# Transformer layer: windowed and grid attention, gated convolutional feed-forward, RMS norms

A Trainium2 kernel in Tile, and a series of changes to it. Each change is traced through the code, then its result is given.

The kernel norms the input, projects it tile by tile into queries, keys and values, runs a windowed rotary attention and a grid attention, and adds the output projection to the residual. A gated feed-forward with a three-tap convolution follows, computed from seven block products, then a down projection and a final norm. Most matmul operands are split into a high and a low F32R part, and `block` sums three products of them in PSUM. PE follows the code order under `tc.manual_schedule`, while `pin`, `behind` and priorities steer the scalar, vector and DMA work. Tile derives the semaphores from reads and writes, and tags with fixed slot counts bound the live tiles.

## The inputs

The reference program's inputs, by name, type and shape:

~~~text
x: float32 [1, 1024, 1024]
norm_mix: float32 [1, 1024]
w_in: float32 [1, 1024, 2304]
sink: float32 [1, 8]
rpb: float32 [1, 8, 15, 31]
norm_a: float32 [1, 512]
norm_b: float32 [1, 512]
w_out: float32 [1, 1024, 1024]
norm_ffn: float32 [1, 1024]
w_gate: float32 [1, 1024, 2816]
w_up: float32 [1, 1024, 2816]
conv_w: float32 [1, 3, 2816]
conv_b: float32 [1, 2816]
w_down: float32 [1, 2816, 1024]
norm_final: float32 [1024]
~~~

## The kernel

This version passes the check below. Parts that the changes do not touch are left out, as marked.

~~~python
from contextlib import ExitStack
import concourse.bass as bass
import concourse.tile as tile
from concourse import mybir
F32 = mybir.dt.float32
F32R = mybir.dt.float32r
AF = mybir.ActivationFunctionType
ALU = mybir.AluOpType
PSUM = bass.MemoryType.PSUM
D, S, HD = 1024, 1024, 64
KT = D // 128
NB = S // 128
HALF = 512
ROT = 16
DFF = 2816
FT = DFF // 128
GROUP = 4
EPS = 1e-6
MASKED = 1e30
LAG, LATE, SOON = 3, 9, 1
KEYS = 12
FILL0, FILL1 = 22, 14
RATES = [41, 50, 22, 22, 23, 22, 13, 19, 17, 15]
SPARE = (3, 6)
AHEAD = 4
GRID_AHEAD = 6
EVA = (1, 3, 5, 8)
WARM = 8
REST = 11
W2 = 64
ROWS, GW, KH, KW = 16, 64, 8, 16
RPB_W = 2 * KW - 1
RPB_LEN = RPB_W * (2 * ROWS - 1)
RAW_LEN = RPB_W * (ROWS - 1) + 24
C_NMIX, C_NFFN, C_NFIN, C_NA, C_NB, C_CW, C_CB, C_SINK = 0, 8, 16, 24, 28, 32, 98, 120
C_END = 128
K_ID, K_MA, K_MB, K_SCALE, K_END = 0, 128, 512, 1152, 1153
def hybrid_layer(tc, xT, w_first, w_in, w_out, w_gate, w_up, w_down, small, sink, rpb, consts, rope, out):
    nc = tc.nc
    with ExitStack() as ctx:
        pool = lambda name, bufs, **kw: ctx.enter_context(tc.tile_pool(name=name, bufs=bufs, **kw))
# ... lines 42 to 45 left out
        inner = lambda name, bufs: attention_pools.enter_context(tc.tile_pool(name=name, bufs=bufs))
# ... lines 47 to 51 left out
        def big(name, tag, dt=F32):
            return lpool.tile([128, S], dt, name=name, tag=tag, bufs=slots[tag])
        def tmp(name, dt=F32, n=S):
            return tpool.tile([128, n], dt, name=name, tag="t", padded_shape=[128, S + 16])
        def bank(name, tag):
            return psum.tile([128, HALF], F32, name=name, tag=tag)
# ... lines 58 to 64 left out
        par = cpool.tile([128, C_END], F32, name="par")
        xts = [big("xt", "op") for _ in range(KT)]
        def load_x(k, part=slice(0, S), queue=nc.sync):
            pin(queue.dma_start(xts[k][:, part], xT[k, :, part]))
        FIRST = [slice(0, 1), slice(1, 2), slice(2, 4), slice(4, 6), slice(6, 8)]
        flat = lambda t, n: t[:, 0:n * 384].rearrange("p (k c) -> p k c", c=384)
        raws = [wpool.tile([128, HALF], F32, name="raw", tag="raw", bufs=2) for _ in range(2)]
        raws = [flat(t[:, :], 1) for t in raws] + [flat(big("r", "op")[:, :], 2) for _ in range(3)]
        his, los = ([wpool.tile([128, HALF], F32R, name=n, tag=n)[:, 0:384] for _ in range(3)] for n in ("whi", "wlo"))
# ... lines 74 to 96 left out
        load_x(7)
        pin(nc.sync.dma_start(par[:, KT:C_SINK], small[:, KT:C_SINK]))
        cst = cpool.tile([128, K_END], F32, name="cst", padded_shape=[128, K_END + 31])
        ident = cst[:, K_ID:K_ID + 128]
        ctx.enter_context(tc.manual_schedule(engines={mybir.EngineType.PE}))
        share = lpool.tile([128, 128], F32, name="share", tag="rstd", bufs=slots["rstd"], padded_shape=[128, S])
        nc.gpsimd.memset(share, 1.0 / D)
        ones = cpool.tile([128, 128], F32R, name="ones")
        eps = cpool.tile([128, 1], F32, name="eps")
        nc.gpsimd.memset(eps, EPS)
        warm = cpool.tile([128, 1], F32, name="warm")
        pin(nc.scalar.activation(warm, eps, AF.Ln))
        pin(nc.scalar.activation(ones, share, AF.Copy))
        warm_ps = psum.tile([128, HALF], F32, name="warm_ps", tag="pt")
        for _ in range(WARM):
            nc.tensor.matmul(warm_ps[:, 0:128], share, share, start=True, stop=True)
        mark = {}
        def behind(*names):
            stack = ExitStack()
            for n in names:
                stack.enter_context(tc.issue_after(mark[n].ins))
            return stack
        def fetch_w(src):
            raw = wpool.tile([128, 4, 128], F32, name="raw", tag="raw", bufs=2)
            nc.sync.dma_start(raw, src)
            return raw
        def halve_w(raw, held=False):
            hi, lo = (wpool.tile([128, 4, 128], F32R, name=n, tag=n) for n in ("whi", "wlo"))
# ... lines 125 to 128 left out
        def load_w(src):
            return halve_w(fetch_w(src), True)
        def block(ps, w, x, h, first, last):
            nc.tensor.matmul(ps, w[0], mv(x[0][:, tsl(h)]), start=first, stop=False)
            nc.tensor.matmul(ps, w[0], mv(x[1][:, tsl(h)]), start=False, stop=False)
            nc.tensor.matmul(ps, w[1], mv(x[0][:, tsl(h)]), start=False, stop=last)
        def product(ps, ws, xs, h):
            for i, (w, x) in enumerate(zip(ws, xs, strict=True)):
                block(ps, w, x, h, i == 0, i == len(ws) - 1)
                yield
        def squares(tiles, engine):
            acc = None
            for t in tiles:
                s2 = tmp("sq")
                for h in range(2):
                    nc.scalar.activation(s2[:, tsl(h)], t[:, tsl(h)], AF.Square)
                    if acc is not None:
                        engine.tensor_tensor(s2[:, tsl(h)], s2[:, tsl(h)], acc[:, tsl(h)], op=ALU.add)
                acc = s2
            return acc
        def add_up(v, sq, tag):
            n = v.shape[-1]
            ps = bank("ss", tag)
            for c in range(n):
                nc.tensor.transpose(ps[:, c * 128:(c + 1) * 128], sq[:, c * 128:(c + 1) * 128], ident)
            return nc.vector.tensor_reduce(v, ps[:, 0:n * 128].rearrange("p (c w) -> p c w", w=128), axis=mybir.AxisListType.X, op=ALU.add)
        def inverse_root(v, dim):
            return nc.scalar.activation(v, v, AF.Sqrt, bias=eps, scale=1.0 / dim), nc.vector.reciprocal(v, v)
        def inverse_narrow(sqs, dim, tag, n=4):
            ps = bank("ss", tag)
            v = cpool.tile([128, n], F32, name="v4", tag="v4", bufs=4, padded_shape=[128, 4])
            if len(sqs) == 1:
                for c in range(n):
                    nc.tensor.transpose(ps[:, c * 128:(c + 1) * 128], sqs[0][:, c * 128:(c + 1) * 128], ident)
                with tc.high_priority(offset=500):
                    nc.vector.tensor_reduce(v, ps[:, 0:n * 128].rearrange("p (c w) -> p c w", w=128), axis=mybir.AxisListType.X, op=ALU.add)
                    mark["narrow root"] = nc.scalar.activation(v, v, AF.Sqrt, bias=eps, scale=1.0 / dim)
            else:
                for i, sq in enumerate(sqs):
                    for c in range(n):
                        nc.tensor.matmul(ps[:, c:c + 1], sq[:, c * 128:(c + 1) * 128], f32(ones[:, 0:1]), start=c == 0 and i == 0,
                                         stop=i == len(sqs) - 1, skip_group_check=True)
                with tc.high_priority(offset=500):
                    nc.scalar.activation(v[:, 0:n], ps[:, 0:n], AF.Sqrt, bias=eps, scale=float(D) / dim)
            with tc.high_priority(offset=500):
                mark["narrow"] = nc.vector.reciprocal(v[:, 0:n], v[:, 0:n])
            return v
        def halve_sum(sq, t):
            n = sq.shape[-1]
            hi, lo = t[:, 0:n], t[:, n:2 * n]
            return (hi, lo), [nc.scalar.activation(hi, sq, AF.Copy), nc.vector.tensor_tensor(lo, sq, f32(hi), op=ALU.subtract)]
        def wide_root(root, parts, dim, tag):
            n = root.shape[-1]
            ps = bank("sw", tag)[:, 0:n]
            for i, x in enumerate(parts):
                nc.tensor.matmul(ps, ones, mv(x), start=i == 0, stop=i == 1)
            return [nc.scalar.activation(sv(root), pv(ps), AF.Ln, bias=eps, scale=float(D) / dim),
                    nc.scalar.activation(root, root, AF.Exp, scale=-0.5)]
        def widen(v, tag, n=4):
            wide = bank("sw", tag)
            for c in range(n):
                nc.tensor.transpose(wide[:, c * 128:(c + 1) * 128], v[:, c:c + 1].to_broadcast([128, 128]), ident)
            return wide
        def evacuate(t, ps, h, grid):
            if not grid:
                mark["copied"] = nc.vector.tensor_tensor(sv(t[:, tsl(h)]), pv(ps[:, :]), sv(rstd1[:, tsl(h)]), op=ALU.mult)
            else:
                o = t[:, :].rearrange("p (b r s c) -> p r s b c", r=ROWS // 2, s=2, c=8)[:, 4 * h:4 * h + 4]
# ... lines 197 to 199 left out
        folded = []
        def rotate(t, n, order=()):
            m = slice(0, n)
            f, u = folded[0]
# ... lines 204 to 259 left out
        later = []
        def split_v(t, halves, then=None):
            v = [big("v", "op", F32R) for _ in halves]
            def group(g, tag="pt"):
                ps = bank("vt", tag)
                for c in range(4):
# ... lines 266 to 285 left out
        def turn(m, t):
            if m == 3:
                va[0], va[1] = split_v(t, (0, 1))
            else:
                rotate(t, 128, ["back"] * (m in (1, 2)))
# ... lines 291 to 322 left out
        def pair_tile(spare=False):
            pairs[0] += 1
            if spare and pairs[0] % 7 in SPARE:
                return lpool.tile([128, 2, 386], F32, name="p", tag="mix", bufs=slots["mix"], padded_shape=[128, 2, 512])
            return apool.tile([128, 2, 386], F32, name="p", tag="p", bufs=5, padded_shape=[128, 2, 392])
        deferred = []
        def exponentials(*order):
            while deferred:
                with tc.high_priority(offset=50):
                    deferred.pop(0)(*order)
        def softmax(st, j, ps, n, bias, nsink=None):
# ... lines 334 to 336 left out
            with tc.high_priority(offset=50):
                nm = spool.tile([128, 1], F32, name="nm")
                if j == 0:
                    st["sm"], st["n"] = spool.tile([128, 2], F32, name="sm"), [n, n]
# ... lines 341 to 347 left out
                widths = list(st["n"])
                def finish(*order):
                    with behind(*order):
                        nc.scalar.activation(p[:, j, 0:e], p[:, j, 0:e], AF.Exp, bias=nm, scale=-1.0, accum_out=sm[:, j:j + 1])
# ... lines 352 to 358 left out
        def split_pt(ps, n):
            ph = apool.tile([128, HALF], F32R, name="ph", tag="ph")
            pl = apool.tile([128, HALF], F32R, name="pl", tag="pl")
# ... lines 362 to 365 left out
        def unit_window(g, b):
# ... lines 367 to 370 left out
            def q_step(j):
                def go():
                    if j % 2 == 0:
                        st["p"] = pair_tile(True)
                    ps, _ = scores(qa[g, j // 2][j % 2], ka[g], b)
                    softmax(st, j % 2, ps, n, mask, nsink[:, 4 * g + j - j % 2:4 * g + j - j % 2 + 2])
                    ps4[j] = st["p"][:, j % 2, :]
                return go
            def t_step(i):
                def go():
                    if i == 0:
                        st["o"] = bank("o", "o")
                    pt = bank("pt", "pt")
                    for j in range(4):
                        nc.tensor.transpose(pt[:, j * 128:(j + 1) * 128], ps4[j][:, i * 128:(i + 1) * 128], ident)
                    ph, pl = split_pt(pt, HALF)
                    exponentials("high")
                    def v_step():
                        o, v = st["o"], va[g]
                        nc.tensor.matmul(o, v[:, cs[i], :], mv(ph[:, :]), start=i == 0, stop=False)
                        nc.tensor.matmul(o, v[:, cs[i], :], mv(pl[:, :]), start=False, stop=i == len(cs) - 1)
                        if i == len(cs) - 1:
                            leave()
                    return v_step
                return go
            def leave():
                ot = apool.tile([128, 2, 128], F32, name="ot", tag="ot", bufs=1, padded_shape=[128, 4, 128])
# ... lines 398 to 407 left out
        def bias_tiles(h):
            raw = apool.tile([128, RAW_LEN], F32, name="rr", tag="rr", bufs=1)
            src = bass.AP(tensor=rpb.tensor, offset=rpb.offset + h * RPB_LEN, ap=[[RPB_W, ROWS], [1, 8], [1, RAW_LEN]])
            nc.sync.dma_start(raw, src)
            x = apool.tile([128, 5, 128], F32, name="xb", tag="xb")
# ... lines 413 to 423 left out
        def units_grid(h):
# ... lines 425 to 428 left out
            def q_step(b):
                def go():
                    if b == 0:
                        bias_of[h] = bias_of.pop(h, None) or bias_tiles(h)
                    if b == 4 and h < 7:
                        bias_of[h + 1] = bias_tiles(h + 1)
                    x = bias_of[h]
                    if b % 2 == 0:
                        st["p"] = pair_tile()
                    sel = slice(2, 5, 2) if b == 0 else slice(0, 3, 2) if b == NB - 1 else slice(1, 4)
                    ps, n = scores(qb[h], kb[h], b)
                    softmax(st, b % 2, ps, n, x[:, sel, :] if n == 256 else w2(x[:, sel, :].rearrange("p c w -> p (c w)")))
                    ps4[b] = st["p"][:, b % 2, :]
                return go
            def t_step(c):
                def go():
                    if c == 0:
                        st["o"] = [bank("o", "o") for _ in range(2)]
                    bs = near(c)
                    pt = bank("pt", "pt")
                    for i, b in enumerate(bs):
                        at = near(b).index(c) * 128
                        nc.tensor.transpose(pt[:, i * 128:(i + 1) * 128], ps4[b][:, at:at + 128], ident)
                    ph, pl = split_pt(pt, 128 * len(bs))
                    def v_step():
                        for half in range(2):
                            inb = [b for b in bs if b // 4 == half]
                            if not inb:
                                continue
                            lo, hi = (inb[0] - bs[0]) * 128, (inb[-1] - bs[0] + 1) * 128
                            dst = st["o"][half][:, (inb[0] % 4) * 128:(inb[-1] % 4 + 1) * 128]
                            final = c == (4 if half == 0 else NB - 1)
                            nc.tensor.matmul(dst, vb[h][:, c, :], mv(ph[:, lo:hi]), start=not st["begun"][half], stop=False, skip_group_check=True)
                            nc.tensor.matmul(dst, vb[h][:, c, :], mv(pl[:, lo:hi]), start=False, stop=final, skip_group_check=True)
                            st["begun"][half] = True
                            if final:
                                leave(half)
                    return v_step
                return go
            def leave(half):
# ... lines 469 to 471 left out
                ot = apool.tile([128, HALF], F32, name="ot", tag="ot", bufs=1)
                w = lambda ap: ap.rearrange("p (b r c s) -> p b s r c", s=2, r=ROWS // 2, c=8)
                o = st["o"][half]
                nc.scalar.activation(ot[me], o[other], AF.Copy)
                dst = mix[i][me, :].rearrange("p (s r b c) -> p b s r c", s=2, b=NB, c=8)[:, 4 * half:4 * half + 4]
                nc.vector.tensor_tensor(dst, w(o[me, :]), w(ot[me, :]), op=ALU.add)
            chunks = [[0], [1, 2], [3, 4], [5, 6, 7]]
            return [([q_step(2 * i), q_step(2 * i + 1)], [t_step(c) for c in chunks[i]]) for i in range(4)]
        done = set()
        mg, h1, norm = [None] * 8, [None] * KT, {"halves": 0}
        class Project:
            def __init__(self, m):
                self.m, self.grid = m, m >= 6
            def load(self):
                raw, self.raw = (fetch_w(w_in[self.m - 3, :, k:k + 4, :]) for k in (0, 4))
                self.w = halve_w(raw)
            def load_rest(self):
                self.w += halve_w(self.raw, self.m == 17)
            def run(self):
                self.t = tmp("t")
                if self.m < 17:
                    for h in range(2):
                        ps = bank("pj", "pj")
                        yield from product(ps, self.w, xg, h)
                        with tc.high_priority(offset=500), behind(*["low"] * (self.m == 3 and h == 1)):
                            evacuate(self.t, ps, h, self.grid)
                else:
                    ps = [bank("pj", "pj") for _ in range(2)]
                    order = [(k, h) for k in range(KT - 2) for h in range(2)] + [(k, h) for h in range(2) for k in (KT - 2, KT - 1)]
                    parts = []
                    for k, h in order:
                        block(ps[h], self.w[k], xg[k], h, k == 0, k == KT - 1)
                        if k == KT - 1:
                            with tc.high_priority(offset=500):
                                evacuate(self.t, ps[h], h, self.grid)
                        yield
                        if parts:
                            split_part(*parts.pop(0))
                        if h and k % 2:
                            i = k // 2
                            mg[i] = big("mgh", "xg", F32R), big("mgl", "xg", F32R)
                            split_part(i, 0)
                            parts.append((i, 1))
                    for part in parts:
                        split_part(*part)
# ... lines 517 to 526 left out
            def __init__(self, d):
                self.d, self.w = d, None
            def load(self):
                self.raw = fetch_w(w_out[self.d, :, 0:4, :])
                if self.d:
                    self.load_rest()
# ... lines 533 to 535 left out
            def run(self):
                d = self.d
                h1[d] = big("h1", "mix" if d < 4 else "op")
                xt = tmp("xr")
                with behind(*["stacked"] * (d > 0)):
                    nc.sync.dma_start(xt, xT[d])
                for h in range(2):
                    ps = bank("pj", "pj")
                    yield from product(ps, self.w, mg[0:4], h)
                    with tc.high_priority(offset=500):
                        nc.vector.tensor_tensor(sv(h1[d][:, tsl(h)]), pv(ps[:, :]), sv(xt[:, tsl(h)]), op=ALU.add)
# ... lines 547 to 550 left out
        jobs = [Project(m) for m in range(3, 18)] + [OutA(d) for d in range(KT)]
        def split_x(k, part=slice(0, S)):
            g, src = col(C_NMIX + k), xts[k][:, part]
            hi, lo = (t[:, part] for t in xg[k])
            pin(nc.scalar.activation(hi, src, AF.Copy, scale=g))
            pin(nc.vector.scalar_tensor_tensor(lo, src, g, f32(hi), op0=ALU.mult, op1=ALU.subtract))
# ... lines 557 to 564 left out
        def split_first_w(k, queue=nc.scalar):
            raw = hi_first_w(k, queue)
            pin(nc.vector.tensor_tensor(los[k], raw, f32(his[k]), op=ALU.subtract))
            for p in first:
                w = slice(128 * p.m, 128 * p.m + 128)
                p.w.append((his[k][:, w], los[k][:, w]))
        def add_square(t, acc):
            s2 = tmp("sq")
            pin(nc.scalar.activation(s2, t, AF.Square))
            if acc is not None:
                mark["squares"] = nc.vector.tensor_tensor(s2, s2, acc, op=ALU.add)
                pin(mark["squares"])
            return s2
        for p in first:
            p.w = []
        for k in range(KT):
# ... lines 581 to 585 left out
        for h in range(2):
            split_x(1, tsl(h))
        acc = add_square(xts[0], None)
        for k in range(2, KT):
            split_first_w(k)
            split_x(k)
            acc = add_square(xts[k - 1], acc)
        acc = add_square(xts[KT - 1], acc)
        pin(nc.sync.dma_start(cst, consts))
        pin(nc.sync.dma_start(par[:, C_SINK:C_END], sink.partition_broadcast(128)))
        nsink = cpool.tile([128, 8], F32, name="nsink")
        pin(nc.vector.tensor_scalar(nsink, par[:, C_SINK:C_END], -1.0, None, op0=ALU.mult))
        quarters = lambda t: t[:, :].rearrange("p (a s w) -> p a s w", a=4, s=2)
        turns = quarters(big("turns", "mix"))
        rc, rs = turns[:, 0], turns[:, 1]
        pin(nc.sync.dma_start(turns[:, 0:2], rope))
        t = quarters(big("f", "mix"))
        folded += [(t[:, 0], t[:, 1]), (t[:, 2], t[:, 3]), (turns[:, 2], turns[:, 3])]
        vs1 = [cpool.tile([128, 4], F32, name="v4", tag="v4", bufs=4) for _ in range(2)]
        def sums_of_squares():
            for i in range(2):
                pin(add_up(vs1[i], acc[:, tsl(i)], "pt"))
            for v in vs1:
                root, mark["root"] = inverse_root(v, D)
                pin(root)
                pin(mark["root"])
        banks = [[bank(tag, tag) for _ in range(2)] for tag in ("pj", "o", "s")]
        TAIL = 2
        for part in range(3):
            for p, ps in zip(first, banks):
                w, x = p.w[0], xg[0]
                nc.tensor.matmul(ps[0], w[part == 1], mv(x[part == 2][:, tsl(0)]), start=part == 0, stop=False)
        for k in range(KT - TAIL):
            for h in range(k == 0, 2):
                for p, ps in zip(first, banks):
                    block(ps[h], p.w[k], xg[k], h, k == 0, False)
        rstd1 = big("rstd1", "rstd")
        for p, ps in zip(first, banks):
            for h in range(2):
                for k in range(KT - TAIL, KT):
                    block(ps[h], p.w[k], xg[k], h, False, k == KT - 1)
                    if p is first[0] and h == 1 and k == KT - TAIL:
                        sums_of_squares()
                if p is first[1] and h == 0:
                    for i in range(2):
                        mark["spread"] = nc.scalar.activation(rstd1[:, tsl(i)], widen(vs1[i], "pt"), AF.Copy)
                        pin(mark["spread"])
        first[0].t, first[1].t, third.t = tmp("t"), tmp("t"), big("t", "mix")
        with behind("squares"):
            jobs[0].load()
        jobs[0].load_rest()
        for p, ps in zip(first, banks):
            for h in range(2):
                evacuate(p.t, ps[h], h, False)
        for p in first:
            with tc.high_priority(offset=400), behind(*["turned"] * p.m):
                turn(p.m, p.t)
        with tc.high_priority(offset=400), behind("spread"):
            nc.scalar.activation(warm, eps, AF.Exp)
        live = {"op": 0}
        needs = lambda m: 4 if m == 0 else 2 if m < 6 or m % 3 == 0 else 3
        waiting = []
        def make_stacks(job):
            with tc.high_priority(offset=400):
                stacks(job.m, job.t)
            done.add(job.m)
        def settle(age):
            for item in list(later):
                item[0] -= 1
                if item[0] <= 0:
                    later.remove(item)
                    item[1]()
            while waiting and (len(waiting) > 1 or age >= (LATE if waiting[0].m == 3 else SOON if waiting[0].m >= 16 else LAG)):
                m = waiting[0].m
                if live["op"] + needs(m) > slots["op"] or m in (6, 9, 12, 15) and age % 8 not in (3, 4):
                    break
                live["op"] += needs(m)
                with behind(*["stack", "low"] * (m == 3)):
                    waiting.pop(0).post()
        aux = {}
        def second_k():
            ka[1] = split_k(first[0].t, 64)
        def rest():
            for i, job in enumerate(jobs):
                if i + 1 < len(jobs):
                    with behind(*[["spread", "root"], ["stack"]][i] if i < 2 else []):
                        jobs[i + 1].load()
                for n, _ in enumerate(job.run()):
                    yield True
                    if i == 0:
                        if n == 8:
                            with behind("copied"):
                                for p in first[:2]:
                                    make_stacks(p)
                        continue
# ... lines 681 to 690 left out
                if isinstance(job, Project):
                    waiting.append(job)
                while len(waiting) > 2:
                    settle(0)
                    if len(waiting) > 2:
                        yield False
        def square_a():
            norm["sq"] = squares(mix[0:4], nc.vector)
        def narrow_a():
            h = norm["halves"]
            norm["halves"] += 1
            with tc.high_priority(offset=500):
                if h == 0:
                    norm["v"] = cpool.tile([128, 8], F32, name="v8")
                add_up(norm["v"][:, 4 * h:4 * h + 4], norm["sq"][:, tsl(h)], "pj")
                if h == 1:
                    inverse_root(norm["v"], 512)
        def wide_a(h):
            def go():
                if h == 0:
                    live["op"] += 1
                    norm["a"] = big("rstda", "op")
                with tc.high_priority(offset=500):
                    nc.scalar.activation(norm["a"][:, tsl(h)], widen(norm["v"][:, 4 * h:4 * h + 4], "pj"), AF.Copy)
            return go
        def normed_a(i, h):
            return lambda: nc.vector.scalar_tensor_tensor(
                mix[i][:, tsl(h)], mix[i][:, tsl(h)], col(C_NA + i), norm["a"][:, tsl(h)], op0=ALU.mult, op1=ALU.mult)
        aux[11, 8], aux[12, 2], aux[12, 5], aux[12, 11], aux[12, 13] = square_a, narrow_a, narrow_a, wide_a(0), wide_a(1)
        for i in range(8):
            aux[13, 1 + i + i // 2] = normed_a(*divmod(i, 2))
        aux[1, KEYS] = second_k
        filler = rest()
        live["op"] = sum(needs(m) for m in range(3))
        def fill(n):
            while n > 0 and next(filler, False):
                n -= 1
        units = []
# ... lines 729 to 746 left out
        def q_until(u, limit):
            nonlocal qpos
            res = []
            while qpos < len(queue_q) and queue_q[qpos][0] <= u and len(res) < limit:
                res.append(queue_q[qpos])
                qpos += 1
            return res
        def run_q(items):
            nonlocal debt
            for u, s in items:
                while any(m not in done for m in flat[u][2]):
                    assert next(filler)
                    debt -= 1
                s()
                if u >= 16 and u % 4 == 3 and s is flat[u][0][-1]:
                    live["op"] -= 3
        sums = {}
        def square_b(u):
            if u == 40:
                sums["b"] = big("sqb", "op")
                for h in range(2):
                    nc.scalar.activation(sums["b"][:, tsl(h)], mix[4][:, tsl(h)], AF.Square)
                return
            s2 = tmp("sq")
            for h in range(2):
                nc.scalar.activation(s2[:, tsl(h)], mix[5 if u == 42 else 6][:, tsl(h)], AF.Square)
                with behind("rest"):
                    nc.vector.tensor_tensor(sums["b"][:, tsl(h)], sums["b"][:, tsl(h)], s2[:, tsl(h)], op=ALU.add)
        pend = None
        for i, item in enumerate(q_until(1, 4 + AHEAD)):
            run_q([item])
            fill(i % 2 + 1)
        fill(FILL1 - 12)
        for u in range(len(flat)):
            q, t, need, kind = flat[u]
            events = []
            if kind == 0:
# ... lines 784 to 789 left out
            else:
                rate = []
                for ts in t:
                    mine = q_until(len(flat) - 1, 1 if events or u > 16 else GRID_AHEAD - 3)
                    events += [("t", ts)] + [("q", item) for item in mine] + [("v", None)]
                    rate += [RATES[2 + (u - 16) // 4] / 8 / (2 + len(mine))] * (2 + len(mine))
            if u in (40, 42, 44):
                square_b(u)
            for (what, e), per in zip(events, rate, strict=True):
                if what == "t":
                    nxt = e()
                elif what == "v":
                    if pend is not None:
                        pend()
                    pend = nxt
# ... lines 805 to 807 left out
                due = max(0, int(debt))
                fill(due)
                debt -= due
            live["op"] -= 7 if u in (7, 15) else 1 if u >= 16 and u % 4 == 3 else 0
        with tc.high_priority(offset=500), behind("high"):
            nc.scalar.activation(warm, eps, AF.Sqrt)
        fill(2)
        pend()
        last = tmp("sq")
        with tc.high_priority(offset=500):
            for h in range(2):
                nc.scalar.activation(last[:, tsl(h)], mix[7][:, tsl(h)], AF.Square)
                nc.vector.tensor_tensor(last[:, tsl(h)], last[:, tsl(h)], sums["b"][:, tsl(h)], op=ALU.add)
        def load_wo(d, early):
            raw = wpool.tile([128, 4, 128], F32, name="raw", tag="raw", bufs=2) if early else half_raw()
# ... lines 823 to 849 left out
        spilled = [dram.tile([128, S], F32, name="h1d", tag=f"h1d{d}") for d in range(KT)]
        half = lambda name: fpool.tile([128, HALF], F32, name=name, tag="tt", bufs=6)
        def split_w(src, n):
            pad = [128, 4, 128]
            hi = fpool.tile([128, n, 128], F32R, name="whi", tag="wh", bufs=9, padded_shape=pad)
            lo = fpool.tile([128, n, 128], F32R, name="wlo", tag="wl", bufs=9, padded_shape=pad)
# ... lines 856 to 858 left out
        def load_raw(src, n):
            raw = fpool.tile([128, n, 128], F32, name="raw", tag="raw", bufs=3, padded_shape=[128, KT, 128])
# ... lines 861 to 863 left out
        def half_raw():
            if not free:
                raw = fpool.tile([128, KT, 128], F32, name="raw", tag="raw", bufs=3)
                free.extend([raw[:, 0:4], raw[:, 4:8]])
            return free.pop(0)
        def load_half(src):
            t = half_raw()
            nc.sync.dma_start(t, src)
            return t
        def group(ps, ws, xs, first, last):
            for i, (w, x) in enumerate(zip(ws, xs, strict=True)):
                x = [mv(y) for y in x]
# ... lines 876 to 884 left out
        B, W = {}, {}
# ... lines 886 to 904 left out
        HEAD = 4
        FH = FT // 2
        FO = [f for k in range(FH) for f in (k, k + FH)]
# ... lines 908 to 910 left out
        wsum = [fpool.tile([128, 4, 128], F32, name="ws", tag="tt", bufs=6) for _ in range(HEAD)]
# ... lines 912 to 950 left out
        class Weights:
            def __init__(self, f):
                self.f = f
                self.steps = [self.load, self.w11, self.w12, self.s1, self.s2, self.s4, self.s3, self.a22]
            def put(self, name, src):
                W[self.f, name] = split_w(src, 4)
            def load(self):
                self.g, self.u = load_raw(w_gate[self.f], KT), load_raw(w_up[self.f], KT)
# ... lines 959 to 962 left out
            def s1(self):
                self.t = fpool.tile([128, 4, 128], F32, name="ws", tag="tt", bufs=6)
# ... lines 965 to 972 left out
            def s3(self):
                s = fpool.tile([128, 4, 128], F32, name="ws", tag="tt", bufs=6)
                nc.vector.tensor_tensor(s, self.g[:, 0:4], self.u[:, 0:4], op=ALU.subtract)
                self.put("s3", s)
            def a22(self):
                self.put("22", self.u[:, 4:8])
            def step(self, n=1):
                for _ in range(n):
                    if self.steps:
                        self.steps.pop(0)()
        class Gated:
            def __init__(self, f, x="s", y="o", z="pj"):
                self.f, self.tags = f, (x, y, z)
            def take(self, name, k, weights, b, first):
                if first:
                    setattr(self, name, bank(name, self.tags[k]))
                ps = getattr(self, name)
                group(ps, W[self.f, weights], B[b], first, True)
                return ps
            def p1(self):
                ps = self.take("x", 0, "11", (1, 1), True)
                self.gs = big("gs", "mix")
                with tc.high_priority(offset=500):
                    mark["opened"] = copy_bank(self.gs[:, 0:HALF], ps)
# ... lines 997 to 999 left out
            def p5(self):
                self.c = big("c", "op")
                copy_bank(self.c[:, HALF:S], self.take("y", 1, "s1", "t1", True))
# ... lines 1003 to 1006 left out
            def p3(self):
                join(self.gs[:, HALF:S], self.take("y", 1, "s4", (2, 2), False), self.gs[:, HALF:S])
            def conv(self):
                f, gs = self.f, self.gs
                cw = lambda i: col(C_CW + 3 * f + i)
                self.cv = cv = big("cv", "op")
                nc.scalar.activation(cv, gs, AF.Identity, bias=col(C_CB + f), scale=cw(1))
                nc.vector.scalar_tensor_tensor(cv[:, 1:S], gs[:, 0:S - 1], cw(0), cv[:, 1:S], op0=ALU.mult, op1=ALU.add)
                nc.vector.scalar_tensor_tensor(cv[:, 0:S - 1], gs[:, 1:S], cw(2), cv[:, 0:S - 1], op0=ALU.mult, op1=ALU.add)
                if self.f != FO[HEAD - 1]:
                    self.smooth()
            def smooth(self):
                nc.scalar.activation(self.cv, self.cv, AF.Silu)
            def p7(self):
                join(self.c[:, HALF:S], self.take("x", 0, "s3", "t3", False), self.c[:, HALF:S])
            def p4(self):
                self.ps = self.take("x", 0, "22", "t4", False)
                if self.f != FO[HEAD - 1]:
                    self.gate()
            def gate(self):
                ps, u = self.ps, self.c
                join(u[:, 0:HALF], ps, self.cv[:, 0:HALF], ALU.mult)
                nc.vector.tensor_tensor(u[:, HALF:S], u[:, HALF:S], self.cv[:, HALF:S], op=ALU.mult)
                k = self.f % FH
                if self.f < FH:
                    first_of[k] = u
                    sub(u[:, HALF:S], u[:, HALF:S], u[:, 0:HALF])
                    names = ("11", k), ("t1", k)
                else:
                    names = ("21", k), ("22", k)
                if self.f in FO[:HEAD]:
                    to_keep.append(lambda: keep(u, *names))
                else:
                    keep(u, *names)
        FH = FT // 2
        X, first_of, to_keep = {}, {}, []
        def keep(t, *names):
            d = dram.tile([128, HALF * len(names)], F32, name="x", tag="x" + "_".join(f"{n}{k}" for n, k in names))
            nc.scalar.dma_start(d, t)
            for i, name in enumerate(names):
                X[name] = d[:, i * HALF:(i + 1) * HALF]
        def sums(unit):
            k = unit.f % FH
            a, b = first_of.pop(k), unit.c
# ... lines 1051 to 1097 left out
        for k in K1:
            B["t4"].append(operand(at(k, 1), "mix" if k else "rstd"))
        for i, u in enumerate(units):
            u.p7()
            head_weights(i, "22")
        w_next = Weights(FO[HEAD])
        for i, u in enumerate(units):
            u.p4()
            w_next.step((2, 2, 1, 0)[i])
            if i < 2:
                units[i + 2].conv()
        NP = KT // 2
        PARTS = [(0, 4), (4, 4), (8, 3)]
        PRODUCTS = [("11", "11"), ("12", "21"), ("s1", "t1"), ("s2", "t2"), ("s4", "22"), ("s3", "t3"), ("22", "t4")]
        order = []
        for p in range(len(PRODUCTS)):
            if p == 0:
# ... lines 1115 to 1130 left out
        def down_weights(p, j, c):
# ... lines 1132 to 1134 left out
            if name[0] == "s":
# ... lines 1136 to 1141 left out
                if name == "s3":
                    src = fpool.tile([128, 4, 128], F32, name="ws", tag="tt", bufs=6)[:, 0:n]
# ... lines 1144 to 1147 left out
        def x_load(p, k):
            t = big("xd", "xg" if counts[0] % (2 * FH) < 16 else "op", F32R)
            counts[0] += 1
            tc.keep_in_program_order(nc.sync.dma_start(f32(t[:, HALF:S]), X[PRODUCTS[p][1], k]))
            xraw[p, k] = t
        def x_split(p, k):
            t = xraw.pop((p, k))
            hi, lo = t[:, 0:HALF], t[:, HALF:S]
            nc.scalar.activation(hi, f32(lo), AF.Copy)
            nc.vector.tensor_tensor(lo, f32(lo), f32(hi), op=ALU.subtract)
            xs[p, k] = hi, lo
# ... lines 1159 to 1164 left out
        loaded, made = [0], [0]
        def prepare(loads, weights):
            while loaded[0] < min(loads, len(order)):
                down_raw(*order[loaded[0]])
                loaded[0] += 1
            while made[0] < min(weights, len(order)):
                down_weights(*order[made[0]])
                made[0] += 1
        pend, owed = None, [units[1], units[3]]
        for i, f in enumerate(FO[HEAD:]):
            u = Gated(f)
            last_one = i + 1 == FT - HEAD
            more = lambda n=1: w_next.step(n) if w_next else None
            if i:
                w_next.step(9)
                w_next = None if last_one else Weights(FO[HEAD + i + 1])
                more()
                u.p1()
                more()
            else:
                u.p1()
                with behind("opened"):
                    units[3].smooth()
                    units[3].gate()
                    w_next.step(9)
                w_next = Weights(FO[HEAD + 1])
                more(2)
            u.p5()
            if pend:
                pend.p4()
                if pend.f >= FH:
                    sums(pend)
            if last_one:
                prepare(2, 0)
            more()
            u.p6()
# ... lines 1201 to 1210 left out
            more()
            if last_one:
                for k in range(4, 6):
                    x_load(0, k)
                u.p7()
            u.p3()
            u.conv()
            if last_one:
                prepare(3, 0)
                with behind("joined"):
                    prepare(3, 1)
            more()
            if not last_one:
                u.p7()
            else:
                with behind("joined"):
                    for k in range(4):
                        x_split(0, k)
                prepare(4, 0)
                with behind("joined"):
                    prepare(4, 2)
                for k in range(6, FH):
                    x_load(0, k)
            more()
            pend = u
        pend.p4()
        sums(pend)
        res = [big("h1", "mix") for _ in range(KT)]
        def residual(d, h):
            tc.keep_in_program_order(nc.sync.dma_start(res[d][:, tsl(h)], spilled[d][:, tsl(h)]))
        with behind("joined"):
            for k in range(4, FH):
                x_split(0, k)
        sq, todo, vs = {}, [], {}
        whole, quarters = slice(0, HALF), (slice(0, HALF // 2), slice(HALF // 2, HALF))
        at_res = lambda d, h, cols: res[d][:, h * HALF + cols.start:h * HALF + cols.stop]
        def add(d, h, ps, cols=whole):
            x = at_res(d, h, cols)
            nc.vector.tensor_tensor(sv(x), pv(ps[:, cols]), sv(x), op=ALU.add)
        def square(d, h):
            s2 = half("s2")
# ... lines 1252 to 1255 left out
        APART = (2, 5)
        def scaled(d, h):
            x = res[d][:, tsl(h)]
            nc.scalar.activation(x, x, AF.Copy, scale=col(C_NFIN + d))
        def finish(h, v, cols=whole, split=False):
            n = (cols.stop - cols.start) // 128
            wide = widen(v, "pt", n)
# ... lines 1263 to 1344 left out
_ROT_ORDER = [0] * HD
# ... lines 1346 to 1348 left out
def _column_order():
    import numpy as np
    a, order = np.arange(64), np.array(_ROT_ORDER)
    tiles = []
    for g in range(2):
        kv = [640 + 64 * e + a if g else 512 + 64 * e + order for e in range(2)]
        tiles += kv + [64 * h + order for h in range(4 * g, 4 * g + 4)]
    for hp in range(4):
        tiles.append(768 + 1024 + 128 * hp + np.arange(128))
        for h in (2 * hp, 2 * hp + 1):
            tiles.append(np.concatenate([768 + 64 * h + a, 768 + 512 + 64 * h + a]))
    return np.concatenate(tiles)
def _constants():
    import numpy as np
# ... lines 1363 to 1409 left out
def kernel(**inputs):
# ... lines 1411 to 1415 left out
    for name, a in _layout(inputs).items():
        arrays[f"in_{name}_dram"] = a
        args.append(nc.dram_tensor(f"in_{name}_dram", a.shape, mybir.dt.from_np(a.dtype), kind="ExternalInput").ap())
    args.append(nc.dram_tensor("out_0_dram", (KT, 128, S), F32, kind="ExternalOutput").ap())
# ... lines 1420 to 1425 left out
~~~

## The check

Each version is built for the chip and then run in the instruction-level simulator with its race detector on. The run must end, and the outputs must be finite and agree with the reference within bounds. A version can fail by a data race (a PSUM bank conflict among them), a semaphore race, a deadlock, NaN or inf, wrong values, a read of memory that it has not written, or a refusal by the build. The simulator fills memory that was never written with NaN and refuses most reads of bytes that still belong to an earlier tile. Tile gives a tile its slot at its first write; tiles of one tag take their slots in the order in which the code first writes them, while other ready work may be reordered; a deadlock over slots is found when the kernel is built.

## Change 1, to the kernel above

~~~diff
--- before.py
+++ after.py
@@ -572,8 +572,9 @@
             s2 = tmp("sq")
             pin(nc.scalar.activation(s2, t, AF.Square))
             if acc is not None:
-                mark["squares"] = nc.vector.tensor_tensor(s2, s2, acc, op=ALU.add)
-                pin(mark["squares"])
+                for w in [tsl(0), tsl(1)] if t is xts[KT - 1] else [slice(0, S)]:
+                    mark["squares"] = nc.vector.tensor_tensor(s2[:, w], s2[:, w], acc[:, w], op=ALU.add)
+                    pin(mark["squares"])
             return s2
         for p in first:
             p.w = []
@@ -591,6 +592,14 @@
             split_x(k)
             acc = add_square(xts[k - 1], acc)
         acc = add_square(xts[KT - 1], acc)
+        rstd1 = big("rstd1", "rstd")
+        halves = []
+        for h in range(2):
+            parts, steps = halve_sum(acc[:, tsl(h)], big("hl", "op", F32R))
+            halves.append(parts)
+            for step in steps:
+                pin(step)
+            mark["squares"] = steps[1]
         pin(nc.sync.dma_start(cst, consts))
         pin(nc.sync.dma_start(par[:, C_SINK:C_END], sink.partition_broadcast(128)))
         nsink = cpool.tile([128, 8], F32, name="nsink")
@@ -619,17 +628,14 @@
             for h in range(k == 0, 2):
                 for p, ps in zip(first, banks):
                     block(ps[h], p.w[k], xg[k], h, k == 0, False)
-        rstd1 = big("rstd1", "rstd")
         for p, ps in zip(first, banks):
             for h in range(2):
                 for k in range(KT - TAIL, KT):
                     block(ps[h], p.w[k], xg[k], h, False, k == KT - 1)
-                    if p is first[0] and h == 1 and k == KT - TAIL:
-                        sums_of_squares()
-                if p is first[1] and h == 0:
-                    for i in range(2):
-                        mark["spread"] = nc.scalar.activation(rstd1[:, tsl(i)], widen(vs1[i], "pt"), AF.Copy)
-                        pin(mark["spread"])
+                    if p is first[1] and h == 0:
+                        i = k - KT + TAIL
+                        with tc.high_priority(offset=500):
+                            mark["spread"] = wide_root(rstd1[:, tsl(i)], halves[i], D, "pt")[1]
         first[0].t, first[1].t, third.t = tmp("t"), tmp("t"), big("t", "mix")
         with behind("squares"):
             jobs[0].load()
@@ -640,8 +646,6 @@
         for p in first:
             with tc.high_priority(offset=400), behind(*["turned"] * p.m):
                 turn(p.m, p.t)
-        with tc.high_priority(offset=400), behind("spread"):
-            nc.scalar.activation(warm, eps, AF.Exp)
         live = {"op": 0}
         needs = lambda m: 4 if m == 0 else 2 if m < 6 or m % 3 == 0 else 3
         waiting = []
@@ -668,7 +672,7 @@
         def rest():
             for i, job in enumerate(jobs):
                 if i + 1 < len(jobs):
-                    with behind(*[["spread", "root"], ["stack"]][i] if i < 2 else []):
+                    with behind(*[["spread", "squares"], ["stack"]][i] if i < 2 else []):
                         jobs[i + 1].load()
                 for n, _ in enumerate(job.run()):
                     yield True
~~~

The first norm's `rstd1` now comes from `halve_sum` and `wide_root` on halves of `acc` instead of `sums_of_squares` and `widen`, with `rstd1` declared earlier and two `hl` tiles added. Two things are to be checked: whether the `hl` tiles get and free their `op` slots without a cycle, and whether `wide_root`, issued inside `first[1]`'s k loop, fills both halves of `rstd1` before `evacuate` reads them.

The `hl` tiles share tag `op` with eight `xts` tiles and three `r` tiles. Each is first written by `nc.scalar.activation(hi, sq, AF.Copy)`, which the code places below every `split_x`, `split_first_w` and `add_square` call, so the slots it may wait for are freed by earlier work that needs no `hl`. Besides the subtraction in `halve_sum`, which reads `hi`, the readers of an `hl` are the two matmuls of `wide_root`. PE runs in code order, and ahead of them stand the `warm_ps` matmuls and products on `xg` and `p.w`, which need no `hl`. Their bank has tag `pt`, used before the first call by `warm_ps`, which nothing reads, and before the second also by the first call, whose Ln needs nothing later. Both `hl` slots are granted and returned.

With `KT` 8 and `TAIL` 2, k is 6 and then 7 for `first[1]`, h 0, so `i` is 0 and then 1. Each call sums hi and lo against 1/1024, then Ln and Exp write `rstd1[:, tsl(i)]`. `evacuate` comes later in the code, so Tile makes it wait for both. `vs1` is never written and takes no slot, and `behind` now names `"squares"`, which is set.

Verdict: it passes the check.

Result: the version passed the check.

## Change 2, to the kernel above

~~~diff
--- before.py
+++ after.py
@@ -99,17 +99,15 @@
         cst = cpool.tile([128, K_END], F32, name="cst", padded_shape=[128, K_END + 31])
         ident = cst[:, K_ID:K_ID + 128]
         ctx.enter_context(tc.manual_schedule(engines={mybir.EngineType.PE}))
-        share = lpool.tile([128, 128], F32, name="share", tag="rstd", bufs=slots["rstd"], padded_shape=[128, S])
-        nc.gpsimd.memset(share, 1.0 / D)
-        ones = cpool.tile([128, 128], F32R, name="ones")
+        ones = cpool.tile([128, 128], F32, name="ones")
+        nc.gpsimd.memset(ones, 1.0 / D)
         eps = cpool.tile([128, 1], F32, name="eps")
         nc.gpsimd.memset(eps, EPS)
         warm = cpool.tile([128, 1], F32, name="warm")
-        pin(nc.scalar.activation(warm, eps, AF.Ln))
-        pin(nc.scalar.activation(ones, share, AF.Copy))
+        pin(nc.scalar.activation(warm, eps, AF.Square))
         warm_ps = psum.tile([128, HALF], F32, name="warm_ps", tag="pt")
         for _ in range(WARM):
-            nc.tensor.matmul(warm_ps[:, 0:128], share, share, start=True, stop=True)
+            nc.tensor.matmul(warm_ps[:, 0:128], ones, ones, start=True, stop=True)
         mark = {}
         def behind(*names):
             stack = ExitStack()
@@ -166,24 +164,13 @@
             else:
                 for i, sq in enumerate(sqs):
                     for c in range(n):
-                        nc.tensor.matmul(ps[:, c:c + 1], sq[:, c * 128:(c + 1) * 128], f32(ones[:, 0:1]), start=c == 0 and i == 0,
+                        nc.tensor.matmul(ps[:, c:c + 1], sq[:, c * 128:(c + 1) * 128], ones[:, 0:1], start=c == 0 and i == 0,
                                          stop=i == len(sqs) - 1, skip_group_check=True)
                 with tc.high_priority(offset=500):
                     nc.scalar.activation(v[:, 0:n], ps[:, 0:n], AF.Sqrt, bias=eps, scale=float(D) / dim)
             with tc.high_priority(offset=500):
                 mark["narrow"] = nc.vector.reciprocal(v[:, 0:n], v[:, 0:n])
             return v
-        def halve_sum(sq, t):
-            n = sq.shape[-1]
-            hi, lo = t[:, 0:n], t[:, n:2 * n]
-            return (hi, lo), [nc.scalar.activation(hi, sq, AF.Copy), nc.vector.tensor_tensor(lo, sq, f32(hi), op=ALU.subtract)]
-        def wide_root(root, parts, dim, tag):
-            n = root.shape[-1]
-            ps = bank("sw", tag)[:, 0:n]
-            for i, x in enumerate(parts):
-                nc.tensor.matmul(ps, ones, mv(x), start=i == 0, stop=i == 1)
-            return [nc.scalar.activation(sv(root), pv(ps), AF.Ln, bias=eps, scale=float(D) / dim),
-                    nc.scalar.activation(root, root, AF.Exp, scale=-0.5)]
         def widen(v, tag, n=4):
             wide = bank("sw", tag)
             for c in range(n):
~~~

The change makes `ones` a plain F32 tile filled by `memset`, drops `share`, warms the scalar engine with Square, and deletes `halve_sum` and `wide_root`. Two things are to be checked: whether no remaining code calls the deleted functions or needs `ones` as F32R, and whether every matmul on `ones`, in the warm-up and in `inverse_narrow`, reads written values of a matching type.

The first norm runs through `sums_of_squares`, that is `add_up` and `inverse_root`, and then `widen`. The second runs through `narrow_a` and `wide_a`, which call the same three. `inverse_narrow` does its own sums, and the last norm's `finish` calls `widen`. None of these paths, as printed, calls `halve_sum` or `wide_root`. The F32R form of `ones` served the matmul `nc.tensor.matmul(ps, ones, mv(x), ...)` inside the deleted `wide_root`; `inverse_narrow` already read it through `f32(ones[:, 0:1])`.

`nc.gpsimd.memset(ones, 1.0 / D)` now writes all 128 by 128 elements, and Tile orders the matmuls behind it. The warm-up multiplies F32 by F32 into `warm_ps`, which nobody reads. `inverse_narrow` takes `ones[:, 0:1]` as F32, the type that `f32` gave before. The value is 1/1024, a power of two, so the removed copy through F32R had changed no bit of it, and `scale=float(D) / dim` still undoes it. `warm` takes a Square of the written `eps`, and its value is not used.

Verdict: it passes the check.

Result: the version passed the check.

## Change 3, on top of change 2

~~~diff
--- before.py
+++ after.py
@@ -1007,11 +1007,7 @@
             def p7(self):
                 join(self.c[:, HALF:S], self.take("x", 0, "s3", "t3", False), self.c[:, HALF:S])
             def p4(self):
-                self.ps = self.take("x", 0, "22", "t4", False)
-                if self.f != FO[HEAD - 1]:
-                    self.gate()
-            def gate(self):
-                ps, u = self.ps, self.c
+                ps, u = self.take("x", 0, "22", "t4", False), self.c
                 join(u[:, 0:HALF], ps, self.cv[:, 0:HALF], ALU.mult)
                 nc.vector.tensor_tensor(u[:, HALF:S], u[:, HALF:S], self.cv[:, HALF:S], op=ALU.mult)
                 k = self.f % FH
@@ -1090,7 +1086,7 @@
         w_next = Weights(FO[HEAD])
         for i, u in enumerate(units):
             u.p4()
-            w_next.step((2, 2, 1, 0)[i])
+            w_next.step(3)
             if i < 2:
                 units[i + 2].conv()
         NP = KT // 2
@@ -1160,22 +1156,13 @@
         pend, owed = None, [units[1], units[3]]
         for i, f in enumerate(FO[HEAD:]):
             u = Gated(f)
+            w_next.step(9)
             last_one = i + 1 == FT - HEAD
+            w_next = None if last_one else Weights(FO[HEAD + i + 1])
             more = lambda n=1: w_next.step(n) if w_next else None
-            if i:
-                w_next.step(9)
-                w_next = None if last_one else Weights(FO[HEAD + i + 1])
-                more()
-                u.p1()
-                more()
-            else:
-                u.p1()
-                with behind("opened"):
-                    units[3].smooth()
-                    units[3].gate()
-                    w_next.step(9)
-                w_next = Weights(FO[HEAD + 1])
-                more(2)
+            more()
+            u.p1()
+            more()
             u.p5()
             if pend:
                 pend.p4()
~~~

The change folds `gate` back into `p4`, drops the deferred `smooth` and `gate` calls on `units[3]`, and steps `w_next` earlier and uniformly. Two things are to be checked: whether `cv` of the unit with `f == FO[HEAD - 1]` has passed through Silu before `p4` multiplies by it, and whether the earlier `w_next` steps fit the nine `wh` and `wl` slots beside the unread head weights.

`FO` interleaves k and k + 11, so it begins 0, 11, 1, 12, and with `HEAD` 4 the name `FO[HEAD - 1]` is 12, the f of `units[3]`. `conv` is untouched: it writes `cv` with `AF.Identity` and two tap additions, then does `if self.f != FO[HEAD - 1]:` before `self.smooth()`. For f 12 that test is false. The Silu of this unit came from the call `units[3].smooth()`, which the diff deletes, and no other printed call reaches it. `p4` now goes straight to `join(u[:, 0:HALF], ps, self.cv[:, 0:HALF], ALU.mult)` and the second-half product, so both halves multiply by the raw convolution.

The weights do fit. After three, six and eight steps, `w_next` has put two, five and seven pairs, beside three, two and one unread `"22"` pairs: five, seven and eight of nine slots.

Nothing is unwritten and no order is broken. But 128 of the 2816 gated channels carry x where Silu(x) belongs, over all 1024 positions, and the down projection spreads them into the output values.

Verdict: it gives wrong values.

Result: the version gave wrong values.

~~~text
output 0 (1, 1024, 1024): relative error 1.861e-01 (under 2e-2 is asked for); farthest at (0, 438, 977): -1.9791369438171387 for -5.6240034103393555
~~~

## Change 4, on top of change 2

~~~diff
--- before.py
+++ after.py
@@ -1203,19 +1203,14 @@
             u.p3()
             u.conv()
             if last_one:
-                prepare(3, 0)
-                with behind("joined"):
-                    prepare(3, 1)
+                prepare(3, 1)
             more()
             if not last_one:
                 u.p7()
             else:
-                with behind("joined"):
-                    for k in range(4):
-                        x_split(0, k)
-                prepare(4, 0)
-                with behind("joined"):
-                    prepare(4, 2)
+                for k in range(4):
+                    x_split(0, k)
+                prepare(4, 2)
                 for k in range(6, FH):
                     x_load(0, k)
             more()
@@ -1225,9 +1220,8 @@
         res = [big("h1", "mix") for _ in range(KT)]
         def residual(d, h):
             tc.keep_in_program_order(nc.sync.dma_start(res[d][:, tsl(h)], spilled[d][:, tsl(h)]))
-        with behind("joined"):
-            for k in range(4, FH):
-                x_split(0, k)
+        for k in range(4, FH):
+            x_split(0, k)
         sq, todo, vs = {}, [], {}
         whole, quarters = slice(0, HALF), (slice(0, HALF // 2), slice(HALF // 2, HALF))
         at_res = lambda d, h, cols: res[d][:, h * HALF + cols.start:h * HALF + cols.stop]
@@ -1338,8 +1332,8 @@
     a, order = np.arange(64), np.array(_ROT_ORDER)
     tiles = []
     for g in range(2):
-        kv = [640 + 64 * e + a if g else 512 + 64 * e + order for e in range(2)]
-        tiles += kv + [64 * h + order for h in range(4 * g, 4 * g + 4)]
+        q = [64 * h + order for h in range(4 * g, 4 * g + 4)]
+        tiles += [512 + 64 * g + order, 640 + 64 * g + a] + q
     for hp in range(4):
         tiles.append(768 + 1024 + 128 * hp + np.arange(128))
         for h in (2 * hp, 2 * hp + 1):
~~~

The change removes the `behind("joined")` edges around `x_split` and `prepare`, and reorders the key and value columns in `_column_order`. Two things are to be checked: whether the new order puts in each tile the heads that `second_k` and `split_v` in `turn` take from it, and whether `x_split` and `prepare`, free of those edges, can be scheduled without a cycle over slots.

Each entry that the `g` loop adds to `tiles` holds 64 columns, so two such entries make one 128-row tile. The new list begins with 512 + `order` and 640 + `a`: tile 0 holds key head 0 and value head 0. Four query heads fill tiles 1 and 2. Then 576 + `order` and 704 + `a` make tile 3 key head 1 and value head 1.

The consumers are unchanged. `second_k` sets `ka[1]` from `split_k(first[0].t, 64)`, which is tile 0, where no column of key head 1 lies; its second 64 rows are value head 0, which `rotate(t, 128, ...)` has also rotated. For m 3, `turn` does `va[0], va[1] = split_v(t, (0, 1))`, so `va[0]` is key head 1. Group 0 sums keys as its values, and group 1 scores its queries against values. All eight windowed heads are wrong.

The edges do no harm by going. `x_split` writes inside a tile whose slot `x_load` already took, and `prepare(3, 1)` and `prepare(4, 2)` make the same loads and weights in the same order. The run ends, with wrong values.

Verdict: it gives wrong values.

Result: the version gave wrong values.

~~~text
output 0 (1, 1024, 1024): relative error 1.092e+00 (under 2e-2 is asked for); farthest at (0, 378, 842): 6.261430263519287 for -9.660625457763672
~~~
